# A change to a kernel

A Trainium2 kernel in Tile for eight cores. Each change is traced through the code before it is run; then its result is given, and at the end why.

## The inputs

From the reference program:

~~~python
D_MODEL = 1024
BATCH = 1
SEQ = 256
DEPTH = 2
CTX_LEN = 256
GRID_W = 64
EPS = 1e-6
NEG = -1e30
LB_FLOOR = 1e-30
ML_HEADS = 4
ML_HD = 96
ML_W = ML_HEADS * ML_HD
ML_CHUNK = 64
M_INIT = -1e30
HG_HEADS = 4
HG_DV = 64
HG_DK = 128
HG_W = HG_HEADS * HG_DV
HG_FW = HG_HEADS * HG_DK
HG_CHUNK = 32
DA_HEADS = 4
DA_HD = 48
DA_VD = 2 * DA_HD
DA_W = DA_HEADS * DA_VD
Q_BLOCK = 128
ROPE_BASE = 10000.0
D_MIX = ML_W + HG_W + DA_W
D_FF = ((8 * D_MODEL + 3 * 256 - 1) // (3 * 256)) * 256
IN_SIZES = (ML_W, ML_W, ML_W, ML_W, 2 * ML_HEADS, 2 * ML_HEADS,
            HG_FW, 2 * HG_FW, HG_W, HG_W,
            2 * DA_HEADS * DA_HD, 2 * DA_HEADS * DA_HD, DA_W)
D_IN = sum(IN_SIZES)
kernel_name = 'hybrid_mlstm_hgrn2_diffattn_dit_block'
_drawn_inputs = setup_float32
def setup_float32(seed: int = 0) -> dict:
    key = jax.random.key(0)
    ks = jax.random.split(key, 24)
    f32 = jnp.float32
    L = DEPTH
    D = D_MODEL
    def nrm(k, shape, s):
        return s * jax.random.normal(k, shape, f32)
    return {
        'x': nrm(ks[0], (BATCH, SEQ, D), 1.0),
        'c': nrm(ks[1], (BATCH, D), 1.0),
        'ctx': nrm(ks[2], (BATCH, CTX_LEN, D), 1.0),
        'c_ctx': nrm(ks[3], (D,), 1.0),
        'w_ada': nrm(ks[4], (L, D, 6 * D), 0.5 * D ** -0.5),
        'b_ada': nrm(ks[5], (L, 6 * D), 0.02),
        'g_pre_mix': 1.0 + nrm(ks[6], (L, D), 0.1),
        'g_post_mix': 1.0 + nrm(ks[7], (L, D), 0.1),
        'g_pre_ffn': 1.0 + nrm(ks[8], (L, D), 0.1),
        'g_post_ffn': 1.0 + nrm(ks[9], (L, D), 0.1),
        'w_in': nrm(ks[10], (L, D, D_IN), D ** -0.5),
        'b_in': nrm(ks[11], (L, D_IN), 0.02),
        'w_out': nrm(ks[12], (L, D_MIX, D), D_MIX ** -0.5),
        'ml_f_bias': jnp.linspace(3.0, 6.0, 2 * ML_HEADS, dtype=f32)[None] + nrm(ks[13], (L, 2 * ML_HEADS), 0.1),
        'ml_norm': 1.0 + nrm(ks[14], (L, ML_W), 0.1),
        'hg_lb': nrm(ks[15], (L, 2 * HG_FW), 1.0),
        'hg_norm': 1.0 + nrm(ks[16], (L, HG_W), 0.1),
        'da_lambda': nrm(ks[17], (L, 4, DA_HD), 0.1),
        'da_norm': 1.0 + nrm(ks[18], (L, DA_VD), 0.1),
        'w_ffn_gate': nrm(ks[19], (L, D, D_FF), D ** -0.5),
        'w_ffn_up': nrm(ks[20], (L, D, D_FF), D ** -0.5),
        'w_ffn_down': nrm(ks[21], (L, D_FF, D), D_FF ** -0.5),
    }
def setup_float32(seed=0):
    import zlib
    import numpy as np
    out = dict(_drawn_inputs(seed))
    spreads = {}
    factors = {}
    for name, (base, spread) in spreads.items():
        noise = np.random.default_rng([zlib.crc32(name.encode()), seed]).standard_normal(out[name].shape)
        drawn = base * np.exp(spread * noise) if base else spread * noise
        out[name] = jnp.asarray(drawn.astype(out[name].dtype))
    for name, factor in factors.items():
        out[name] = (out[name] * factor).astype(out[name].dtype)
    return out
def setup_inputs():
    return {k: jnp.asarray(v).astype(jnp.bfloat16) for k, v in setup_float32(0).items()}
~~~

## The kernel

This version passes the check below. Parts that the changes do not touch are left out, as marked.

~~~python
import math
import numpy as np
import ml_dtypes
import concourse.bass as bass
import concourse.tile as tile
from concourse import mybir
from concourse.kernels.custom_comms.mesh import (
    tile_mesh_allgather_device,
    tile_mesh_alltoall_device,
)
BF = mybir.dt.bfloat16
F32 = mybir.dt.float32
I8 = mybir.dt.int8
A = mybir.AluOpType
AF = mybir.ActivationFunctionType
AX = mybir.AxisListType
GROUPS = [list(range(8))]
EPS = 1e-6
NEG = -1e30
EXP_SET = "natural_log_exp_and_others"
SILU_SET = "silu_and_others"
CLAMP = -43.0
LN_S = -57.0 * math.log(2.0)
O_MQ, O_MK, O_MV, O_MO = 0, 384, 768, 1152
O_I, O_F = 1536, 1544
O_HQ, O_HF, O_HI, O_HG = 1552, 2064, 3088, 3344
O_DQ, O_DK, O_DV = 3600, 3984, 4368
LEVELS = (1, 2, 4, 8, 16, 32, 64)
C_MK, C_DK, C_MQ, C_DQ, C_HQ = 0, 96, 192, 288, 384
C_F, C_T, C_OG = 512, 768, 1028
N_WIN = 1188
T_MV, T_G, T_HI, T_DV = 0, 96, 100, 164
def input_shard_spec():
    full = ("core_a", "core_b", "hbm")
    return {
        "w_ada": (None, None, full),
        "b_ada": (None, full),
        "w_ffn_gate": (None, None, full),
        "w_ffn_up": (None, None, full),
        "w_ffn_down": (None, full, None),
    }
# ... lines 42 to 47 left out
    tri = np.stack([np.stack([suf[a], suf[b], pre[a], pre[b]], axis=1) for a, b in (dirs[0], dirs[1])], axis=0)
    lev = np.zeros((128, 2, 2, 7, 64), np.float32)
    for li, b in enumerate(LEVELS):
# ... lines 51 to 80 left out
        ident=np.eye(128).astype(bf), tri=tri.astype(bf), lev=lev.astype(bf), masks=masks.astype(bf),
        rope=rope_g, perm=perm.astype(bf), half=half_mask,
    )
def kernel(tc, ins, outs):
    nc = tc.nc
    V, S, G, PE, SP = nc.vector, nc.scalar, nc.gpsimd, nc.tensor, nc.sync
    out = outs[0]
    K = _consts()
# ... lines 89 to 103 left out
    ):
        cnt = [0]
        def T(shape, dt=F32, name=None):
            cnt[0] += 1
            nm = (name or "t") + str(cnt[0])
            return pers.tile(shape, dt, name=nm, tag=nm)
        def W(shape, dt, tag, bufs=None):
            cnt[0] += 1
            kw = {} if bufs is None else {"bufs": bufs}
            return work.tile(shape, dt, name=tag + str(cnt[0]), tag=tag, **kw)
        def PB(pool, shape, dt=F32):
            cnt[0] += 1
            return pool.tile(shape, dt, name="ps" + str(cnt[0]), tag=pool.name)
        turn = [0]
        def PS(shape, dt=F32):
            turn[0] += 1
            return PB((p_att, p_hg, p_g, p_att)[turn[0] % 4], shape, dt)
        def PT(shape, dt=BF):
            return PB(p_sm, shape, dt)
        S.preload_act_table_set(EXP_SET)
        wada = [pers.tile([128, 8, 768], BF, name="wada0", tag="ffn"), None]
# ... lines 125 to 127 left out
        S.dma_start(out=crow[0:8, :], in_=ins["c"][0].rearrange("(k p) -> k p", p=128))
        S.dma_start(out=crow[8:16, :], in_=ins["c_ctx"].rearrange("(k p) -> k p", p=128))
        ident = T([128, 128], BF, "ident")
        S.dma_start(out=ident[:], in_=nc.inline_tensor(K["ident"], name="c_ident")[:])
        rows = T([128, 128], BF, "rows")
        R_ADA = 64
        S.dma_start(out=rows[R_ADA:R_ADA + 12, :], in_=ins["b_ada"].rearrange("l (j p) -> (l j) p", p=128))
# ... lines 135 to 141 left out
        S.preload_act_table_set(EXP_SET)
        def warm(lhsT, n, rhs=None):
            ps = PS([128, 512])
            r = ident[:].unsqueeze(1).to_broadcast([128, 4, 128]) if rhs is None else rhs
            for _ in range(n):
                PE.matmul(ps[:, 0:r.free_size()], lhsT=lhsT, rhs=r, start=True, stop=True)
# ... lines 148 to 150 left out
        def win_seg(l, c, n, src):
            SP.dma_start(out=win[l][:, :, c:c + n], in_=ins["w_in"][l].rearrange("(k p) c -> p k c", p=128)[:, :, src])
        SEGS = dict(mv=(C_T + T_MV, 96, O_MV), hi=(C_T + T_HI, 64, O_HI), dv=(C_T + T_DV, 96, O_DV),
                    f0=(C_F, 128, O_HF), f1=(C_F + 128, 128, O_HF + 512), mk=(C_MK, 96, O_MK), mq=(C_MQ, 96, O_MQ), hq=(C_HQ, 128, O_HQ),
                    dk=(C_DK, 96, O_DK), dq=(C_DQ, 96, O_DQ), mo=(C_OG, 96, O_MO), hg=(C_OG + 96, 64, O_HG))
        def load_win(l, names, after=None):
            for nm in names:
                c, n, o = SEGS[nm]
                if after is not None:
                    G.tensor_copy(out=win[l][0:1, 0, c:c + 1], in_=after)
                win_seg(l, c, n, ds(sp_h * n + o, n))
        def load_wif(l):
            SP.dma_start(out=wif[:, l], in_=ins["w_in"][l].rearrange("(k p) c -> p k c", p=128)[:, :, O_I:O_I + 16])
        def win_gates(l):
            d = win[l]
            wv = wif[:, l].rearrange("p k (x q) -> p k x q", x=2)
            V.tensor_copy(out=d[:, :, C_T + T_G:C_T + T_G + 4:2], in_=wv[:, :, :, ds((1 - v_g) * 4 + v_h, 1)].rearrange("p k x q -> p k (x q)"))
            V.tensor_copy(out=d[:, :, C_T + T_G + 1:C_T + T_G + 4:2], in_=wv[:, :, :, ds(v_pid, 1)].rearrange("p k x q -> p k (x q)"))
        WIN_0 = ("mv", "hi")
        WIN_1 = ("dv", "f0", "f1", "mk", "mq", "hq", "dk", "dq", "mo", "hg")
        WIN_A = ("mv", "hi", "dv", "dk", "dq", "mk", "mq", "hq")
        WIN_B = ("mo", "hg", "f0", "f1")
        load_wif(0)
        load_win(0, WIN_0)
        BM, BD, BH, BV, BI, BFB, NB = 0, 384, 672, 1056, 1184, 1200, 1208
# ... lines 176 to 179 left out
        brow_all = pers.tile([1, 2, 4752], BF, name="brow_all", tag="wa")
# ... lines 181 to 183 left out
        def load_wout(l, after=None):
            w = ins["w_out"][l]
            wout.append(pers.tile([128, 4, 2, 1024], BF, name="wout%d" % l, tag="wout"))
            if after is not None:
                G.tensor_copy(out=wout[l][0:1, 0, :, 0], in_=after.to_broadcast([1, 2]))
                G.tensor_copy(out=wout[l][96:97, 0, 0, 0:1], in_=after)
                G.tensor_copy(out=wout[l][32:33, 0, 1, 0:1], in_=after)
            SP.dma_start(out=wout[l][0:96, :, 0, :], in_=w[0:384].rearrange("(h p) c -> p h c", p=96))
            hg = w[384:640].rearrange("(h p) c -> p h c", p=64)
            SP.dma_start(out=wout[l][96:128, :, 0, :], in_=hg[0:32])
            SP.dma_start(out=wout[l][0:32, :, 1, :], in_=hg[32:64])
            SP.dma_start(out=wout[l][32:128, :, 1, :], in_=w[640:1024].rearrange("(h p) c -> p h c", p=96))
        def load_ffn(l, after=None):
            ffn = pers.tile([128, 2 * 8 * 352 + 3 * 1024], BF, name="ffn%d" % l, tag="ffn")
            wg.append(ffn[:, 0:2816].rearrange("p (k c) -> p k c", k=8))
            wu.append(ffn[:, 2816:5632].rearrange("p (k c) -> p k c", k=8))
            wd.append(ffn[:, 5632:8704].rearrange("p (k c) -> p k c", k=3))
            if after is not None:
                for c in (0, 2816, 5632, 7680):
                    G.tensor_copy(out=ffn[0:1, c:c + 1], in_=after)
            SP.dma_start(out=wg[l], in_=ins["w_ffn_gate"][l].rearrange("(k p) c -> p k c", p=128))
            SP.dma_start(out=wu[l], in_=ins["w_ffn_up"][l].rearrange("(k p) c -> p k c", p=128))
            SP.dma_start(out=wd[l][:, 0:2, :], in_=ins["w_ffn_down"][l, 0:256].rearrange("(k p) c -> p k c", p=128))
            SP.dma_start(out=wd[l][0:96, 2, :], in_=ins["w_ffn_down"][l, 256:352])
# ... lines 208 to 212 left out
        S.activation(out=ce[:], in_=cv[:], func=AF.Exp, scale=-1.0)
# ... lines 214 to 255 left out
            SP.dma_start(out=tab['tri'][:], in_=nc.inline_tensor(K["tri"], name="c_tri")[ds(sp_g, 1)].rearrange("a p x t -> (a p) x t"))
# ... lines 257 to 263 left out
            SP.dma_start(out=tab['lev'][:], in_=nc.inline_tensor(K["lev"], name="c_lev")[:])
# ... lines 265 to 270 left out
        tri, rope, perm, hmask, lev, masks, xown = (tab[n] for n in ("tri", "rope", "perm", "hmask", "lev", "masks", "xown"))
# ... lines 272 to 306 left out
        neg_i = T([128, 128], BF, "negi")
# ... lines 308 to 337 left out
        wada[1] = pers.tile([128, 8, 768], BF, name="wada1", tag="wa")
# ... lines 339 to 372 left out
        def lower_bounds():
            p = PT([128, 256], F32)
            PE.matmul(p[:], lhsT=ones_bf[0:1, :], rhs=lbrow[:, 1].rearrange("a d c -> a (d c)"), start=True, stop=False)
            PE.matmul(p[:], lhsT=neg_row[:], rhs=lbrow[:, 0].rearrange("a d c -> a (d c)"), start=False, stop=True)
            o = T([128, 2, 256], F32, "lbo")
            e = W([128, 256], F32, "ta")
            d = W([128, 256], F32, "tb")
            V.tensor_copy(out=d[:], in_=p[:])
            S.activation(out=e[:], in_=d[:], func=AF.Abs)
            S.activation(out=e[:], in_=e[:], func=AF.Exp, scale=-1.0)
            S.activation(out=e[:], in_=e[:], func=AF.Ln, bias=1.0)
            V.scalar_tensor_tensor(out=o[:, 0], in0=d[:], scalar=0.0, in1=e[:], op0=A.min, op1=A.subtract)
            S.activation(out=o[:, 0], in_=o[:, 0], func=AF.Exp)
            V.tensor_scalar(out=o[:, 0], in0=o[:, 0], scalar1=1e-30, scalar2=None, op0=A.max)
            V.scalar_tensor_tensor(out=o[:, 1], in0=d[:], scalar=0.0, in1=e[:], op0=A.max, op1=A.add)
            V.tensor_scalar(out=o[:, 1], in0=o[:, 1], scalar1=-1.0, scalar2=LN_S, op0=A.mult, op1=A.add)
            v = o[:].rearrange("p x (d c) -> p x d c", d=2)
            return v[:, 0], v[:, 1]
# ... lines 391 to 394 left out
        def rstd_cols(dst, src, n):
            S.activation(out=dst, in_=src, func=AF.Ln, scale=1.0 / n, bias=eps_t[:])
            S.activation(out=dst, in_=dst, func=AF.Exp, scale=-0.5)
        xres = T([128, 8, 2, 32], F32, "xres")
        ENG = {mybir.EngineType.PE, mybir.EngineType.DVE, mybir.EngineType.Activation}
        def bsum(sq):
            pss = PB(p_sm, [128, 32])
            for k in range(8):
                PE.matmul(pss[:], lhsT=ones_bf[:], rhs=sq[:, k, :], start=(k == 0), stop=(k == 7))
            return pss
        def bsum_rstd(pss):
            r = W([128, 32], F32, "rstdw", 3)
            S.activation(out=r[:], in_=pss[:], func=AF.Ln, scale=1.0 / 1024, bias=eps_t[:])
            S.activation(out=r[:], in_=r[:], func=AF.Exp, scale=-0.5)
            return r[:].unsqueeze(1).to_broadcast([128, 8, 32])
        def sec(m, i):
            return m[:, :, i].unsqueeze(2).to_broadcast([128, 8, 32])
        def chain(z, gg, a, s, i, dst, n_warm=0):
            pz = PB(p_g, [128, 8, 32])
            z(pz)
            yield
            sq = W([128, 8, 32], BF, "sq", 2)
            S.activation(out=sq[:], in_=pz[:], func=AF.Square)
            zg = W([128, 8, 32], F32, "zg2", 2)
            V.tensor_tensor(out=zg[:], in0=pz[:], in1=sec(gg, i), op=A.mult)
            pss = bsum(sq)
            yield
            r = bsum_rstd(pss)
            V.tensor_tensor(out=zg[:], in0=zg[:], in1=r, op=A.mult)
            V.tensor_tensor(out=xres[:, :, i, :], in0=xres[:, :, i, :], in1=zg[:], op=A.add)
            if a is None:
                return
            yield
            sq = W([128, 8, 32], BF, "sq", 2)
            S.activation(out=sq[:], in_=xres[:, :, i, :], func=AF.Square)
            xg = W([128, 8, 32], F32, "zg2", 2)
            V.tensor_tensor(out=xg[:], in0=xres[:, :, i, :], in1=sec(a, i), op=A.mult)
            pss = bsum(sq)
            if n_warm:
                warm(ident[:], n_warm, flat3(sq[:]))
            yield
            r = bsum_rstd(pss)
            V.tensor_tensor(out=xg[:], in0=xg[:], in1=r, op=A.mult)
            h = W([128, 8, 32], BF, "h2")
            V.tensor_tensor(out=h[:], in0=xg[:], in1=sec(s, i), op=A.add)
            if n_warm:
                warm(ident[:], n_warm, flat3(h[:]))
            tile_mesh_allgather_device(tc, flat4(dst[:]), flat3(h[:]), "R p f -> S p R f", replica_groups=GROUPS)
            yield
        def run(*gens):
            for g in gens:
                for _ in g:
                    pass
        flat3 = lambda ap: ap.rearrange("p k t -> p (k t)")
        flat4 = lambda ap: ap.rearrange("p r k t -> p r (k t)")
        halls = {}
        def out_proj(l, i, ymix):
            m = mods[l]
            def z(pz):
                for j in range(8):
                    for x in range(8):
                        PE.matmul(pz[:, j, :], lhsT=wout[l][:, x // 2, x % 2, j * 128:j * 128 + 128], rhs=ymix[:, x // 2, x % 2, :],
                                  start=(x == 0), stop=(x == 7))
            halls[i] = W([128, 8, 8, 32], BF, ("q0", "q3")[i], 1)
            return chain(z, m["gg1"], m["a2"], m["s2"], i, halls[i], 8 if l == 1 else 6 * (1 - i))
        def ffn_steps(l, i):
            m = mods[l]
            hall = halls[i]
            act = W([128, 3, 256], BF, "act", 2)
            if l == 1:
                tc.keep_in_program_order(S.preload_act_table_set(SILU_SET))
            pgus = {}
            def gate_up(f):
                fw = 128 if f < 2 else 96
                pgus[f] = PB(p_att, [128, 2, 256])
                for x, wt in enumerate((wg[l], wu[l])):
                    for k in range(8):
                        PE.matmul(pgus[f][0:fw, x, :], lhsT=wt[:, k, f * 128:f * 128 + fw], rhs=hall[:, :, k, :], start=(k == 0), stop=(k == 7))
            sgs = {}
            def silu_pre(f):
                fw = 128 if f < 2 else 96
                sg = sgs[f] = W([128, 256], F32, "sg2", 2)[0:fw, :]
                gp = pgus[f][0:fw, 0, :]
                if l == 1:
                    S.activation(out=sg, in_=gp, func=AF.Silu)
                else:
                    V.tensor_scalar(out=sg, in0=gp, scalar1=CLAMP, scalar2=None, op0=A.max)
                    S.activation(out=sg, in_=sg, func=AF.Exp, scale=-1.0)
                    S.activation(out=sg, in_=sg, func=AF.Ln, bias=1.0)
                    S.activation(out=sg, in_=sg, func=AF.Exp, scale=-1.0)
            def silu_post(f):
                fw = 128 if f < 2 else 96
                if l == 0:
                    V.tensor_tensor(out=sgs[f], in0=sgs[f], in1=pgus[f][0:fw, 0, :], op=A.mult)
                V.tensor_tensor(out=act[0:fw, f, :], in0=sgs[f], in1=pgus[f][0:fw, 1, :], op=A.mult)
            zs = W([128, 8, 8, 32], BF, ("q1", "q4")[i], 1)
            pds = []
            def down(jj, q, fs):
                j = 2 * jj + q
                for f in fs:
                    fw = 128 if f < 2 else 96
                    PE.matmul(pds[jj][:, q, :], lhsT=wd[l][0:fw, f, j * 128:j * 128 + 128], rhs=act[0:fw, f, :], start=(f == 0), stop=(f == 2))
            def down_start():
                pds.extend(PB(p, [128, 2, 256]) for p in (p_hg, p_hg, p_g, p_att))
                for jj in range(4):
                    down(jj, 0, (0, 1))
            def down_end(jj):
                down(jj, 0, (2,))
                down(jj, 1, (0, 1, 2))
                src = pds[jj][:].rearrange("p j (r t) -> p r j t", t=32)
                if jj % 2 == 0:
                    V.tensor_copy(out=zs[:, :, 2 * jj:2 * jj + 2, :], in_=src)
                else:
                    S.activation(out=zs[:, :, 2 * jj:2 * jj + 2, :], in_=src, func=AF.Copy)
            def send():
                zr = zrs[i] = W([128, 8, 8, 32], BF, ("q2", "q5")[i], 1)
                if l == 1:
                    tc.keep_in_program_order(S.preload_act_table_set(EXP_SET))
                    warm(ident[:], 12, zs[:, :, 7, :])
                tile_mesh_alltoall_device(tc, flat4(zr[:]), flat4(zs[:]), replica_groups=GROUPS)
            return gate_up, silu_pre, silu_post, down_start, down_end, send, zs
        def ffn(l, i):
            gu, pre, post, start, end, send, _ = ffn_steps(l, i)
            gu(0), pre(0), gu(1), pre(1), post(0), gu(2), pre(2), post(1), post(2)
            start()
            for jj in range(4):
                end(jj)
            send()
        zrs = {}
        def ffn_out(l, i):
            def z(pz):
                for r in range(8):
                    PE.matmul(flat3(pz[:]), lhsT=ident[:], rhs=flat3(zrs[i][:, r]), start=(r == 0), stop=(r == 7))
            if l == 1:
                return chain(z, mods[l]["gg2"], None, None, i, None)
            halls[i] = W([128, 8, 8, 32], BF, ("q0", "q3")[i], 1)
            return chain(z, mods[l]["gg2"], mods[1]["a1"], mods[1]["s1"], i, halls[i])
        def next_input(i):
            src = halls[i][:].rearrange("p r k c -> p k r c")
            dst = hT0[:].rearrange("p k a (r c) -> p k a r c", c=32)
            for tile, g in ((1 + i, v_g), (3 * i, 1 - v_g)) if i == 1 else ((3 * i, 1 - v_g), (1 + i, v_g)):
                for kh in range(2):
                    kk = slice(4 * kh, 4 * kh + 4)
                    V.tensor_copy(out=dst[:, kk, tile], in_=src[:, kk, ds(g * 4, 4), :])
        def mixers(l, hT, after_projections=None):
# ... lines 540 to 544 left out
            def proj(pool, c, n, mov, nt):
                ps = PB(pool, [128, 512])
                for k in range(8):
                    PE.matmul(ps[0:n, 0:nt], lhsT=w[:, k, c:c + n], rhs=mov(k), start=(k == 0), stop=(k == 7))
                return ps
# ... lines 550 to 564 left out
            def rope_raw(ps, bias, n):
                raw = W([96, 512], BF, "draw")
                S.activation(out=raw[:, 0:n], in_=ps[0:96, 0:n], func=AF.Identity, bias=bias)
                return raw
            def roped(raw, n, m, r0, dst):
                pr = PB(p_hg, [128, 256])
                PE.matmul(pr[0:96, 0:m], lhsT=perm[:], rhs=raw[:, 0:m], start=True, stop=True)
                ta = W([96, 256], F32, "ta")
                V.tensor_tensor(out=ta[:, 0:m], in0=raw[:, 0:m], in1=rope[:, 0, r0:r0 + m], op=A.mult)
                tb = W([96, 256], F32, "tb")
                V.tensor_tensor(out=tb[:, 0:m], in0=pr[0:96, 0:m], in1=rope[:, 1, r0:r0 + m], op=A.mult)
                V.tensor_tensor(out=dst[:, 0:m], in0=ta[:, 0:m], in1=tb[:, 0:m], op=A.add)
                if m < n:
                    G.tensor_copy(out=dst[:, m:n], in_=raw[:, m:n])
            def p_t(a):
                ps = PB(p_att, [128, 260])
                for k in range(8):
                    PE.matmul(ps[:], lhsT=hT[:, k, a, :], rhs=w[:, k, C_T:C_T + 260], start=(k == 0), stop=False)
                PE.matmul(ps[:, T_G + 2:T_G + 4], lhsT=ones_bf[0:1, :], rhs=frow[:, l, :], start=False, stop=False)
                PE.matmul(ps[:], lhsT=ones_bf[0:1, :], rhs=trow[:, l, :], start=False, stop=True)
                V.tensor_copy(out=gsel[:, a, :], in_=ps[:, T_G:T_G + 4])
                S.activation(out=tm[:, a, :], in_=ps[:], func=AF.Copy)
            lfh = W([128, 2, 2, 4], BF, "lfh", 1)
            def log_forget():
                fx = gsel[:, :, 2:4]
                lf = W([128, 2, 4], F32, "lf", 1)
                t1 = W([128, 4, 2], F32, "gt1", 1)
                V.scalar_tensor_tensor(out=t1[:], in0=fx, scalar=-1.0, in1=fx, op0=A.mult, op1=A.max)
                S.activation(out=t1[:], in_=t1[:], func=AF.Exp, scale=-1.0)
                S.activation(out=t1[:], in_=t1[:], func=AF.Ln, bias=1.0)
                V.scalar_tensor_tensor(out=lf[:].rearrange("p d a -> p a d"), in0=fx, scalar=0.0, in1=t1[:], op0=A.min, op1=A.subtract)
                V.tensor_copy(out=lfh[:, 0], in_=lf[:])
                V.tensor_tensor(out=lfh[:, 1], in0=lf[:], in1=lfh[:, 0], op=A.subtract)
            def p_f(b):
                ps = PB(p_hg, [128, 2, 256])
                for q in range(2):
                    a = 2 * b + q
                    for k in range(8):
                        PE.matmul(ps[:, q, :], lhsT=hT[:, k, a, :], rhs=w[:, k, C_F:C_F + 256], start=(k == 0), stop=False)
                    PE.matmul(ps[:, q, :], lhsT=ones_bf[0:1, :], rhs=brow[:, l, BH + 128:BH + 384], start=False, stop=True)
                V.tensor_scalar(out=u[:, 2 * b:2 * b + 2].rearrange("p a d c -> p (a d c)"), in0=ps[:].rearrange("p a c -> p (a c)"),
                                scalar1=-80.0, scalar2=None, op0=A.max)
            bown = W([128, 2, 2], F32, "bown", 1)
            dgs = []
            def cum_forget():
                pb = PB(p_sm, [128, 2, 4])
                for x in range(2):
                    la = lfh[:, x, 0, :]
                    mmf(pb[:, 0, :], tri[:, 2, :], la, x == 0, False)
                    mmf(pb[:, 0, 2:3], ones_bf[:], la[:, 3:4], False, False)
                    mmf(pb[:, 0, 0:2], ones_bf[:], la[:, 3:4].to_broadcast([128, 2]), False, False)
                    mmf(pb[:, 0, 0:2], ones_bf[:], la[:, 2:3].to_broadcast([128, 2]), False, False)
                    mmf(pb[:, 0, 1:2], ones_bf[:], la[:, 0:1], False, x == 1)
                for x in range(2):
                    lb_ = lfh[:, x, 1, :]
                    mmf(pb[:, 1, :], tri[:, 3, :], lb_, x == 0, False)
                    mmf(pb[:, 1, 3:4], ones_bf[:], lb_[:, 2:3], False, False)
                    mmf(pb[:, 1, 1:2], ones_bf[:], lb_[:, 2:3], False, False)
                    mmf(pb[:, 1, 1:2], ones_bf[:], lb_[:, 3:4], False, x == 1)
                gg = W([128, 2, 4], F32, "gg", 1)
                V.tensor_tensor(out=gg[:], in0=gsel[:, :, 0:2].rearrange("p a d -> p d a"), in1=pb[:], op=A.subtract)
                V.tensor_copy(out=bown[:, :, 0:ns], in_=pb[:, :, 1:1 + ns])
                for d in range(2):
                    dg = W([128, 4, 128], F32, "pm")
                    V.tensor_tensor(out=dg[:], in0=ident_f[:].unsqueeze(1).to_broadcast([128, 4, 128]),
                                    in1=gg[:, d, :].unsqueeze(2).to_broadcast([128, 4, 128]), op=A.mult)
                    dgs.append(dg)
            def p_g2():
                for d in range(2):
                    pg = PB(p_g, [128, 512])
                    PE.matmul(pg[:], lhsT=ones_f[:], rhs=flat(dgs[d][:]), start=True, stop=True)
                    Gm.append(pg)
            half = lambda q: (lambda k: flat(hT[:, k, 2 * q:2 * q + 2, :]))
            raws = {}
            def p_mk(q):
                ps = proj(p_att, C_MK, 96, half(q), 256)
                S.activation(out=mk[:, 256 * q:256 * q + 256], in_=ps[0:96, 0:256], func=AF.Identity, bias=bcol(0))
            def p_mq():
                ps = proj(p_att, C_MQ, 96, mov_own, on)
                V.tensor_scalar(out=flat(mq[:, 0:ns]), in0=ps[0:96, 0:on], scalar1=bcol(2), scalar2=96.0 ** -0.5, op0=A.add, op1=A.mult)
            def p_dk(q):
                ps = proj(p_att, C_DK, 96, half(q), 256)
                if q == 0:
                    raws["k"] = rope_raw(ps, bcol(1), 256)
                else:
                    S.activation(out=dk[:, 256:512], in_=ps[0:96, 0:256], func=AF.Identity, bias=bcol(1))
            def p_hq():
                ps = proj(p_att, C_HQ, 128, mov_own, on)
                S.activation(out=hq, in_=ps[:, 0:on], func=AF.Identity, bias=bcol(3, 128))
            def p_dq():
                ps = proj(p_att, C_DQ, 96, mov_own, on)
                raws["q"] = rope_raw(ps, bcol(4), on)
            def rope_k():
                roped(raws["k"], 256, 256, 0, dk)
            def rope_q():
                roped(raws["q"], on, 128, 128, dq)
            def p_og():
                pog = PB(p_att, [128, 2, 160])
                for i in range(ns):
                    for k in range(8):
                        PE.matmul(pog[:, i, :], lhsT=hT[:, k, 1 + i, :], rhs=w[:, k, C_OG:C_OG + 160], start=(k == 0), stop=False)
                    PE.matmul(pog[:, i, :], lhsT=ones_bf[0:1, :], rhs=orow[:, l, :], start=False, stop=True)
                V.tensor_scalar(out=og[:, 0:ns], in0=pog[:, 0:ns], scalar1=CLAMP, scalar2=None, op0=A.max)
                S.activation(out=gt[:, 0:ns, 96:160], in_=pog[:, 0:ns, 96:160], func=AF.Copy)
            hq = W([128, 256], F32, "hq", 1)[:, 0:on]
            gt_ = {}
            def gates(x):
                if not gt_:
                    gt_["La"], gt_["Lp"] = W([128, 4, 2, 128], F32, "q2", 1), W([128, 4, 2, 128], F32, "q3", 1)
                    LKS = W([128, 2, 2, 4, 2, 128], BF, "zs", 1)
                    gt_["LK"] = LKS[:, 0]
                    gt_["LS"] = LKS[:, 1].rearrange("p x a d c -> p (x a d c)").rearrange("p (d x a c) -> p d x a c", d=2, x=2, a=4)
                sl = slice(2 * x, 2 * x + 2)
                two = lambda t: t[:, sl].rearrange("p a d c -> p (a d c)")
                La, Lp, LK, LS = gt_["La"], gt_["Lp"], gt_["LK"], gt_["LS"]
                S.activation(out=two(E_), in_=two(u), func=AF.Exp, scale=-1.0)
                S.activation(out=two(Lp), in_=two(E_), func=AF.Ln, scale=2.0 ** -57, bias=lns_t[:])
                if l == 0:
                    V.tensor_scalar(out=two(La), in0=two(E_), scalar1=1e-30, scalar2=None, op0=A.mult)
                    V.scalar_tensor_tensor(out=two(LK[:, 1]), in0=two(u), scalar=-LN_S, in1=two(Lp), op0=A.add, op1=A.add)
                else:
                    lb, ln1m = lbs["lb"], lbs["ln1m"]
                    V.tensor_tensor(out=La[:, sl], in0=E_[:, sl], in1=lb.unsqueeze(1).to_broadcast([128, 2, 2, 128]), op=A.mult)
                    G.tensor_tensor(out=u[:, sl], in0=u[:, sl], in1=ln1m.unsqueeze(1).to_broadcast([128, 2, 2, 128]), op=A.subtract)
                    V.tensor_tensor(out=two(LK[:, 1]), in0=two(u), in1=two(Lp), op=A.add)
                S.activation(out=two(La), in_=two(La), func=AF.Ln, scale=2.0 ** -57, bias=lns_t[:])
                V.tensor_tensor(out=two(LK[:, 0]), in0=two(La), in1=two(Lp), op=A.subtract)
                for d, g in ((0, 1 - v_g), (1, v_g)):
                    V.tensor_copy(out=LS[:, d, :, sl, :], in_=LK[:, :, sl, ds(g, 1), :].rearrange("p x a d c -> p x a (d c)"))
            def queries():
                for j in range(2):
                    V.tensor_scalar(out=dqj[:, j, 0:on], in0=dq[:, 0:on], scalar1=hmask[:, j:j + 1], scalar2=None, op0=A.mult)
                hqe = W([128, 256], F32, "ta")[:, 0:on]
                V.tensor_scalar(out=hqe, in0=hq, scalar1=CLAMP, scalar2=None, op0=A.max)
                S.activation(out=hqe, in_=hqe, func=AF.Exp, scale=-1.0)
                S.activation(out=hqe, in_=hqe, func=AF.Ln, bias=1.0)
                S.activation(out=hqe, in_=hqe, func=AF.Exp, scale=-1.0)
                V.tensor_tensor(out=flat(qs[:, 0:ns]), in0=hq, in1=hqe, op=A.mult)
            if l == 0:
                with tc.manual_schedule(engines={mybir.EngineType.PE}):
                    p_t(0), p_t(1), p_t(2), p_t(3), log_forget()
                    p_f(0), p_f(1), cum_forget(), gates(0)
                    p_mk(0), p_mk(1), p_g2(), gates(1), p_mq(), p_dk(0), p_dk(1), p_hq(), rope_k(), p_dq(), p_og(), rope_q()
            else:
                with tc.manual_schedule(engines=ENG):
                    p_t(0), p_t(1)
                    lbs["lb"], lbs["ln1m"] = lower_bounds()
                    p_f(0)
                    next_input(1)
                with tc.manual_schedule(engines={mybir.EngineType.PE}):
                    p_t(2), p_t(3), log_forget(), p_f(1), gates(0), cum_forget()
                    p_mk(0), p_mk(1), p_g2(), gates(1), p_mq(), p_dk(0), p_dk(1), p_hq(), rope_k(), p_dq(), p_og(), rope_q()
            queries()
            if after_projections is not None:
                after_projections()
            ocat = W([128, 2, 256], F32, "ocat", 1)
            ss = W([128, 2, 3], F32, "ss", 1)
            PARTS = ((0, 96), (96, 160), (160, 256))
            def out_part(i, x, po):
                lo, hi = PARTS[x]
                jk = W([128, 96], BF, "jk")
                S.activation(out=jk[:, 0:hi - lo], in_=po, func=AF.Square, scale=(hi - lo) ** -0.5, accum_out=ss[:, i, x:x + 1])
                V.tensor_copy(out=ocat[:, i, lo:hi], in_=po)
            def weighted_av(i, x, terms, v0, dv):
                pt = PB(p_att, [128, 4, 128])
                lo = min(t[1] for t in terms)
                for j in range(lo, 4):
                    use = [t for t in terms if t[1] <= j <= t[2]]
                    for n_, (av, _, _, dgm) in enumerate(use):
                        PE.matmul(pt[:, j, :], lhsT=av[:, j * 128:j * 128 + 128], rhs=dgm[:], start=(n_ == 0), stop=(n_ == len(use) - 1))
                aT = W([128, 4, 128], BF, "aT", 3)
                S.activation(out=aT[:, lo:4], in_=pt[:, lo:4], func=AF.Copy)
                yield
                po = PT([128, dv], F32)
                for j in range(lo, 4):
                    PE.matmul(po[:], lhsT=aT[:, j, :], rhs=tm[:, j, v0:v0 + dv], start=(j == lo), stop=(j == 3))
                out_part(i, x, po[:])
# ... lines 742 to 760 left out
            LK, LS = gt_["LK"], gt_["LS"]
            KA, KB = PB(p_hg, [128, 4, 128]), PB(p_hg, [128, 2, 128])
            LA, NA, LB, NB_ = LS[:, 0, 0], LS[:, 0, 1], LS[:, 1, 0], LS[:, 1, 1]
# ... lines 764 to 801 left out
            def mlstm_out(i):
                pS = PB(p_att, [128, 512])
                k0 = 256 * i
                PE.matmul(pS[:, k0:512], lhsT=mq[:, i, :], rhs=mk[:, k0:512], start=True, stop=True)
                terms = []
                for d in range(2):
                    dd = W([128, 512], BF, "dd", 3)
                    if i == 0:
                        lo, hi = 128 * d, 512
                        S.activation(out=dd[:, lo:hi], in_=Gm[d][:, lo:hi], func=AF.Exp, bias=nMx[:, d, i:i + 1])
                    else:
                        lo, hi = 256, 512 - 128 * d
                        S.activation(out=dd[:, 256:384], in_=dmc[d][:], func=AF.Exp, bias=nMx[:, d, i:i + 1])
                        if d == 0:
                            S.activation(out=dd[:, 384:512], in_=Gm[d][:, 384:512], func=AF.Exp, bias=nMx[:, d, i:i + 1])
                    av = W([128, 512], BF, "av", 4)
                    V.tensor_tensor_reduce(out=av[:, lo:hi], in0=pS[:, lo:hi], in1=dd[:, lo:hi], scale=1.0, scalar=0.0,
                                           op0=A.mult, op1=A.add, accum_out=den[:, d, i:i + 1])
                    dgm = W([128, 128], BF, "dgm", 4)
                    terms.append((av, lo // 128, hi // 128 - 1, dgm))
                V.tensor_tensor(out=emt[:, :, i], in0=den[:, :, i], in1=emt[:, :, i], op=A.max)
                V.scalar_tensor_tensor(out=den[:, :, i], in0=den[:, :, i], scalar=-1.0, in1=emt[:, :, i], op0=A.mult, op1=A.max)
                V.reciprocal(out=den[:, :, i], in_=den[:, :, i])
                for d in range(2):
                    V.tensor_scalar(out=terms[d][3][:], in0=ident[:], scalar1=den[:, d, i:i + 1], scalar2=None, op0=A.mult)
                run(weighted_av(i, 0, terms, T_MV, 96))
            def diff_out(i):
                k0 = 256 * i
                mx = W([128, 2], F32, "dmx")
                zs = W([128, 2], F32, "dzs")
                rz = W([128, 2], F32, "drz")
                terms = []
                for j in range(2):
                    pS = PB(p_att, [128, 512])
                    PE.matmul(pS[:, k0:512], lhsT=dqj[:, j, i * 128:i * 128 + 128], rhs=dk[:, k0:512], start=True, stop=True)
                    V.reduce_max(out=mx[:, j:j + 1], in_=pS[:, k0:512], axis=AX.X, negate=True)
                    e = W([128, 512], BF, "de", 4)
                    S.activation(out=e[:, k0:512], in_=pS[:, k0:512], func=AF.Exp, bias=mx[:, j:j + 1], accum_out=zs[:, j:j + 1])
                    dgm = W([128, 128], BF, "dgm", 4)
                    terms.append((e, k0 // 128, 3, dgm))
                yield
                V.reciprocal(out=rz[:], in_=zs[:])
                V.tensor_scalar(out=terms[0][3][:], in0=ident[:], scalar1=rz[:, 0:1], scalar2=None, op0=A.mult)
                V.tensor_scalar(out=terms[1][3][:], in0=ident[:], scalar1=rz[:, 1:2], scalar2=neglam[:, l:l + 1], op0=A.mult, op1=A.mult)
                yield from weighted_av(i, 2, terms, T_DV, 96)
            def hgrn_out(i):
                a = 1 + i
                X = [PB(p_hg, [128, 4, 128]) for _ in range(4)]
                for qk in (1, 0):
                    for d in range(2):
                        e = d if qk == 1 else 1 - d
                        for li, b in enumerate(LEVELS):
                            o = X[(0 if qk == 1 else 2) + li // 4][:, li % 4, :].rearrange("p (n e b) -> p n e b", e=2, b=b)[:, :, e, :]
                            has_l = not (qk == 1 and b == 1)
                            if has_l:
                                mmf(o, LK[:, 0, a, d, :], lev[:, d, qk, li, :].rearrange("p (n b) -> p n b", b=b), True, qk == 0)
                            if qk == 1:
                                ni = neg_i[:].rearrange("p (n e b) -> p n e b", e=2, b=b)[:, :, e, :]
                                mmf(o, LK[:, 1, a, d, :], ni, not has_l, True)
                mmf(X[1][:, 3, :], LK[:, 1, a, 0, :], neg_i[:], True, True)
                mmf(X[3][:, 3, :], LA[:, a, :], tri[:, 2, :], True, True)
                Xe = W([128, 16, 128], BF, "Xe")
                for t in range(4):
                    S.activation(out=Xe[:, 4 * t:4 * t + 4], in_=X[t][:], func=AF.Exp)
                V.tensor_tensor(out=Xe[:, 8:16], in0=Xe[:, 8:16], in1=qs[:, i].unsqueeze(1).to_broadcast([128, 8, 128]), op=A.mult)
                pm = W([128, 8, 128], BF, "pm")
                for hf in range(2):
                    P = PB(p_hg, [128, 4, 128])
                    for t in range(4):
                        li = 4 * hf + t
                        if li < 7:
                            mmf(P[:, t, :], Xe[:, li, :], Xe[:, 8 + li, :], True, True)
                        else:
                            mmf(P[:, t, :], Xe[:, 7, :], qs[:, i], True, False)
                            mmf(P[:, t, :], xR[:, i], qs[:, i], False, True)
                    V.tensor_tensor(out=pm[:, 4 * hf:4 * hf + 4], in0=P[:], in1=masks[:, 4 * hf:4 * hf + 4], op=A.mult)
                po = PT([128, 64], F32)
                for li in range(8):
                    mmf(po[:], pm[:, li, :], vv(a), li == 0, False)
                if i == 0:
                    mmf(po[:], Xe[:, 15, :], st[:, 0, :], False, False)
                    mmf(po[:], xR[:, 2], st[:, 1, :], False, True)
                else:
                    mmf(po[:], Xe[:, 15, :], st[:, 2, :], False, True)
                out_part(i, 1, po[:])
            rs = W([128, 2, 3], F32, "rs", 1)
            yb = W([128, 2, 256], BF, "yb", 1)
            def finish(i):
                rstd_cols(rs[:, i], ss[:, i], 1.0)
                for x, (lo, hi) in enumerate(PARTS):
                    gsrc = og[:, i, lo:hi] if x < 2 else gain[:, l, lo:hi]
                    V.scalar_tensor_tensor(out=yb[:, i, lo:hi], in0=ocat[:, i, lo:hi], scalar=rs[:, i, x:x + 1], in1=gsrc, op0=A.mult, op1=A.mult)
                pt = PB(p_att, [128, 2, 128], BF)
                for f in range(2):
                    PE.transpose(pt[:, f, :], yb[:, i, f * 128:f * 128 + 128], ident[:])
                ysend = ysends[(l + i) % 2]
                V.tensor_copy(out=ysend[:, ds(v_g * 4, 4), :, :].rearrange("p r f t -> p f r t"),
                              in_=pt[:].rearrange("p f (r t) -> p f r t", t=32))
                yrecv = W([128, 8, 2, 32], BF, "yrecv")
                if l == 1:
                    warm(ident[:], 3, ysend[:].rearrange("p r f t -> p (r f t)"))
                tile_mesh_alltoall_device(tc, yrecv[:].rearrange("p r f t -> p r (f t)"), ysend[:].rearrange("p r f t -> p r (f t)"),
                                          replica_groups=GROUPS)
                ymix = W([128, 4, 2, 32], BF, "ymix")
                G.tensor_copy(out=ymix[:].rearrange("p r f t -> p r (f t)"), in_=yrecv[:, ds(g_g * 4, 4)].rearrange("p r f t -> p r (f t)"))
                if l == 0 and i == 0:
                    load_win(1, WIN_A, yrecv[0:1, 0, 0, 0:1])
                return ymix
            o_ = og[:, 0:ns]
            S.activation(out=o_, in_=o_, func=AF.Exp, scale=-1.0)
            S.activation(out=o_, in_=o_, func=AF.Ln, bias=1.0)
            S.activation(out=o_, in_=o_, func=AF.Exp, scale=-1.0)
            V.tensor_tensor(out=o_, in0=o_, in1=gain[:, l, 0:160].unsqueeze(1).to_broadcast([128, ns, 160]), op=A.mult)
            V.tensor_tensor(out=og[:, 0:ns, 96:160], in0=og[:, 0:ns, 96:160], in1=gt[:, 0:ns, 96:160], op=A.mult)
            mlstm_out(0)
            hgrn_out(0)
            run(diff_out(0))
            y_lat = finish(0)
            if ns == 1:
                return run(out_proj(1, 0, y_lat))
            mlstm_out(1)
            hgrn_out(1)
            lat = out_proj(0, 0, y_lat)
            with tc.manual_schedule(engines=ENG):
                diff = diff_out(1)
                next(diff), next(lat), next(diff), next(lat), next(lat)
                run(diff)
                y_ctx = finish(1)
                run(lat)
                return y_ctx
        ENG = {mybir.EngineType.PE, mybir.EngineType.DVE, mybir.EngineType.Activation}
        mods = [mod0, None]
        def prepare_next():
            p_x = PT([128, 8, 64])
            for k in range(8):
                PE.transpose(p_x[:, k, :], xown[:, k * 128:(k + 1) * 128], ident[0:64, 0:64])
            V.tensor_copy(out=xres[:].rearrange("p k s i -> p (k s i)"), in_=p_x[:].rearrange("p k t -> p (k t)"))
            small_rows()
            mods[1] = ada(1)
            win[1] = pers.tile([128, 8, N_WIN], BF, name="win1", tag="wa")
            win_gates(1)
        def next_weights():
            load_wout(1, hT0[0:1, 0, 2, 0:1])
            load_ffn(1, hT0[0:1, 0, 2, 0:1])
        y_ctx = mixers(0, hT0, prepare_next)
        with tc.manual_schedule(engines=ENG):
            ctx = out_proj(0, 1, y_ctx)
            gu, pre, post, start, end, send, _ = ffn_steps(0, 0)
            next(ctx), next(ctx)
            gu(0), next(ctx), next(ctx), gu(1), next(ctx)
            load_win(1, WIN_B, halls[0][0:1, 0, 0, 0:1])
            pre(0), gu(2), pre(1), post(0)
            gu_c, pre_c, post_c, start_c, end_c, send_c, zr_c = ffn_steps(0, 1)
            pre(2), post(1), gu_c(0), post(2), start(), pre_c(0)
            end(0), end(1), end(2), end(3), send()
            lat = ffn_out(0, 0)
            gu_c(1), post_c(0), pre_c(1), gu_c(2), post_c(1), pre_c(2), next(lat), next(lat)
            post_c(2), start_c(), next(lat), end_c(0), end_c(1), next(lat), end_c(2), end_c(3), send_c(), next(lat)
            warm(ident[:], 12, zr_c[:, :, 7, :])
            ctx = ffn_out(0, 1)
            next(ctx), next(ctx)
            warm(ident[:], 8, zr_c[:, :, 7, :])
            next(ctx), next(ctx)
# ... lines 965 to 983 left out
~~~

## The check

Each version is built for the chip and then run in the instruction-level simulator with its race detector on. The run must end, and the outputs must be finite and agree with the reference within bounds. A version can fail by a data race, a semaphore race, a deadlock, NaN or inf, wrong values, a read of memory that it has not written, or a refusal by the build. The simulator fills memory that was never written with NaN and refuses most reads of bytes that still belong to an earlier tile. Tile gives a tile its slot at its first write; tiles of one tag take their slots in the order in which the code first writes them, while other ready work may be reordered; a deadlock over slots is found when the kernel is built.

## Change 1, to the kernel above

~~~diff
--- before.py
+++ after.py
@@ -431,14 +431,14 @@
             V.tensor_tensor(out=xg[:], in0=xres[:, :, i, :], in1=sec(a, i), op=A.mult)
             pss = bsum(sq)
             if n_warm:
-                warm(ident[:], n_warm, flat3(sq[:]))
+                warm(ident[:], 6, flat3(sq[:]))
             yield
             r = bsum_rstd(pss)
             V.tensor_tensor(out=xg[:], in0=xg[:], in1=r, op=A.mult)
             h = W([128, 8, 32], BF, "h2")
             V.tensor_tensor(out=h[:], in0=xg[:], in1=sec(s, i), op=A.add)
             if n_warm:
-                warm(ident[:], n_warm, flat3(h[:]))
+                warm(ident[:], max(0, n_warm - 6), flat3(h[:]))
             tile_mesh_allgather_device(tc, flat4(dst[:]), flat3(h[:]), "R p f -> S p R f", replica_groups=GROUPS)
             yield
         def run(*gens):
@@ -456,7 +456,7 @@
                         PE.matmul(pz[:, j, :], lhsT=wout[l][:, x // 2, x % 2, j * 128:j * 128 + 128], rhs=ymix[:, x // 2, x % 2, :],
                                   start=(x == 0), stop=(x == 7))
             halls[i] = W([128, 8, 8, 32], BF, ("q0", "q3")[i], 1)
-            return chain(z, m["gg1"], m["a2"], m["s2"], i, halls[i], 8 if l == 1 else 6 * (1 - i))
+            return chain(z, m["gg1"], m["a2"], m["s2"], i, halls[i], 14 if l == 1 else 6 * (1 - i))
         def ffn_steps(l, i):
             m = mods[l]
             hall = halls[i]
@@ -691,6 +691,27 @@
                 V.tensor_tensor(out=two(LK[:, 0]), in0=two(La), in1=two(Lp), op=A.subtract)
                 for d, g in ((0, 1 - v_g), (1, v_g)):
                     V.tensor_copy(out=LS[:, d, :, sl, :], in_=LK[:, :, sl, ds(g, 1), :].rearrange("p x a d c -> p x a (d c)"))
+            Xes = {}
+            def levels(i):
+                a = 1 + i
+                LK, LA = gt_["LK"], gt_["LS"][:, 0, 0]
+                X = [PB(p_hg, [128, 4, 128]) for _ in range(4)]
+                for qk in (1, 0):
+                    for d in range(2):
+                        e = d if qk == 1 else 1 - d
+                        for li, b in enumerate(LEVELS):
+                            o = X[(0 if qk == 1 else 2) + li // 4][:, li % 4, :].rearrange("p (n e b) -> p n e b", e=2, b=b)[:, :, e, :]
+                            has_l = not (qk == 1 and b == 1)
+                            if has_l:
+                                mmf(o, LK[:, 0, a, d, :], lev[:, d, qk, li, :].rearrange("p (n b) -> p n b", b=b), True, qk == 0)
+                            if qk == 1:
+                                ni = neg_i[:].rearrange("p (n e b) -> p n e b", e=2, b=b)[:, :, e, :]
+                                mmf(o, LK[:, 1, a, d, :], ni, not has_l, True)
+                mmf(X[1][:, 3, :], LK[:, 1, a, 0, :], neg_i[:], True, True)
+                mmf(X[3][:, 3, :], LA[:, a, :], tri[:, 2, :], True, True)
+                Xe = Xes[i] = W([128, 16, 128], BF, "Xe")
+                for t in range(4):
+                    S.activation(out=Xe[:, 4 * t:4 * t + 4], in_=X[t][:], func=AF.Exp)
             def queries():
                 for j in range(2):
                     V.tensor_scalar(out=dqj[:, j, 0:on], in0=dq[:, 0:on], scalar1=hmask[:, j:j + 1], scalar2=None, op0=A.mult)
@@ -704,16 +725,17 @@
                 with tc.manual_schedule(engines={mybir.EngineType.PE}):
                     p_t(0), p_t(1), p_t(2), p_t(3), log_forget()
                     p_f(0), p_f(1), cum_forget(), gates(0)
-                    p_mk(0), p_mk(1), p_g2(), gates(1), p_mq(), p_dk(0), p_dk(1), p_hq(), rope_k(), p_dq(), p_og(), rope_q()
+                    p_mk(0), p_mk(1), p_g2(), gates(1), p_hq(), levels(0), p_mq(), p_dk(0), p_dk(1), rope_k(), p_dq(), p_og(), rope_q(), levels(1)
             else:
                 with tc.manual_schedule(engines=ENG):
                     p_t(0), p_t(1)
+                    next_input(1)
+                    p_f(0)
                     lbs["lb"], lbs["ln1m"] = lower_bounds()
-                    p_f(0)
-                    next_input(1)
                 with tc.manual_schedule(engines={mybir.EngineType.PE}):
                     p_t(2), p_t(3), log_forget(), p_f(1), gates(0), cum_forget()
-                    p_mk(0), p_mk(1), p_g2(), gates(1), p_mq(), p_dk(0), p_dk(1), p_hq(), rope_k(), p_dq(), p_og(), rope_q()
+                    p_hq(), p_og(), p_mq(), p_g2(), gates(1), levels(0)
+                    p_mk(0), p_mk(1), p_dk(0), p_dk(1), rope_k(), p_dq(), rope_q()
             queries()
             if after_projections is not None:
                 after_projections()
@@ -845,24 +867,7 @@
                 V.tensor_scalar(out=terms[1][3][:], in0=ident[:], scalar1=rz[:, 1:2], scalar2=neglam[:, l:l + 1], op0=A.mult, op1=A.mult)
                 yield from weighted_av(i, 2, terms, T_DV, 96)
             def hgrn_out(i):
-                a = 1 + i
-                X = [PB(p_hg, [128, 4, 128]) for _ in range(4)]
-                for qk in (1, 0):
-                    for d in range(2):
-                        e = d if qk == 1 else 1 - d
-                        for li, b in enumerate(LEVELS):
-                            o = X[(0 if qk == 1 else 2) + li // 4][:, li % 4, :].rearrange("p (n e b) -> p n e b", e=2, b=b)[:, :, e, :]
-                            has_l = not (qk == 1 and b == 1)
-                            if has_l:
-                                mmf(o, LK[:, 0, a, d, :], lev[:, d, qk, li, :].rearrange("p (n b) -> p n b", b=b), True, qk == 0)
-                            if qk == 1:
-                                ni = neg_i[:].rearrange("p (n e b) -> p n e b", e=2, b=b)[:, :, e, :]
-                                mmf(o, LK[:, 1, a, d, :], ni, not has_l, True)
-                mmf(X[1][:, 3, :], LK[:, 1, a, 0, :], neg_i[:], True, True)
-                mmf(X[3][:, 3, :], LA[:, a, :], tri[:, 2, :], True, True)
-                Xe = W([128, 16, 128], BF, "Xe")
-                for t in range(4):
-                    S.activation(out=Xe[:, 4 * t:4 * t + 4], in_=X[t][:], func=AF.Exp)
+                a, Xe = 1 + i, Xes[i]
                 V.tensor_tensor(out=Xe[:, 8:16], in0=Xe[:, 8:16], in1=qs[:, i].unsqueeze(1).to_broadcast([128, 8, 128]), op=A.mult)
                 pm = W([128, 8, 128], BF, "pm")
                 for hf in range(2):
@@ -875,6 +880,7 @@
                             mmf(P[:, t, :], Xe[:, 7, :], qs[:, i], True, False)
                             mmf(P[:, t, :], xR[:, i], qs[:, i], False, True)
                     V.tensor_tensor(out=pm[:, 4 * hf:4 * hf + 4], in0=P[:], in1=masks[:, 4 * hf:4 * hf + 4], op=A.mult)
+                yield
                 po = PT([128, 64], F32)
                 for li in range(8):
                     mmf(po[:], pm[:, li, :], vv(a), li == 0, False)
@@ -914,17 +920,16 @@
             V.tensor_tensor(out=o_, in0=o_, in1=gain[:, l, 0:160].unsqueeze(1).to_broadcast([128, ns, 160]), op=A.mult)
             V.tensor_tensor(out=og[:, 0:ns, 96:160], in0=og[:, 0:ns, 96:160], in1=gt[:, 0:ns, 96:160], op=A.mult)
             mlstm_out(0)
-            hgrn_out(0)
+            run(hgrn_out(0))
             run(diff_out(0))
             y_lat = finish(0)
             if ns == 1:
                 return run(out_proj(1, 0, y_lat))
             mlstm_out(1)
-            hgrn_out(1)
             lat = out_proj(0, 0, y_lat)
             with tc.manual_schedule(engines=ENG):
-                diff = diff_out(1)
-                next(diff), next(lat), next(diff), next(lat), next(lat)
+                diff, hgrn = diff_out(1), hgrn_out(1)
+                next(hgrn), next(diff), next(lat), run(hgrn), next(diff), next(lat), next(lat)
                 run(diff)
                 y_ctx = finish(1)
                 run(lat)
~~~

### Trace

1. The diff, hunk by hunk.
 - `chain`: the warm count after the second square becomes 6, and after `h` it becomes `max(0, n_warm - 6)`. Touches `PS` tiles, no live data.
 - `out_proj`: `n_warm` for l=1 goes from 8 to 14.
 - `levels(i)` is new: four `p_hg` banks `X`, then an `Xe` tile (tag "Xe", 4 KiB a partition) kept in `Xes[i]`.
 - Projection order. l=0: `p_hq(), levels(0)` come after `gates(1)`, with `levels(1)` at the end. l=1: `next_input(1)` and `lower_bounds()` swap around `p_f(0)`; `p_hq`, `p_og`, `p_mq` go early; `levels(0)` follows `gates(1)`.
 - `hgrn_out` loses the level block, takes `Xes[i]`, and becomes a generator with one `yield` before `po`.
 - Tail: `run(hgrn_out(0))`; `hgrn_out(1)` moves into the ENG schedule, interleaved with `diff` and `lat`.

2. Warm counts. l=1: 6, then 14-6 = 8. l=0, i=0: 6, then 0. l=0, i=1: `n_warm` is 0 and `if n_warm` skips both. The right operand has 8*32 = 256 columns, half a bank. With n=0, does `PS` make a tile that blocks a pool? The loop `for _ in range(n)` runs no matmul, so the tile has no first write and takes no slot; it has no reader either. `turn` still advances once, so later `PS` pool choices are as before. How the builder treats a tile without accesses is not printed, and no printed line turns it into a fault.

3. Names in `levels`. `gt_["LK"]` is created in the first `gates` call, and both orders put `gates(0)` and `gates(1)` before `levels(0)`. i=0 reads a=1, written by `gates(0)` (slice 0:2). i=1 reads a=2, written by `gates(1)` (slice 2:4). `gt_["LS"][:, 0, 0]` equals the later `LA = LS[:, 0, 0]`, shape [p, a, c]. `lev`, `tri` and `neg_i` are kernel-scope tiles traced before `mixers`. `mmf` is already used by `cum_forget`. Whether lines 764 to 801 rewrite `LS` in place is left out; the two names there beginning with N look like inputs, and nothing printed writes them after `gates`.

4. The accumulation inside X. Each pair is `mmf(o, LK[:,0]..., True, qk == 0)` followed at once by the `neg_i` matmul with start False when `has_l`. For b=1, qk=1 there is only the start=True matmul. The Trainium skill's PSUM page says a `first_mm` clears bits over the whole bank and not the data. Only an open group could be harmed, and each two-matmul group closes before the next opens. The PE issues this in program order under the manual schedule, and PSUM writes land in issue order. The last two matmuls write column blocks `X[1][:, 3]` and `X[3][:, 3]`; li runs 0..6, so blocks 0..3 and 0..2 are used by the loop and block 3 of X[1] and X[3] is free. All 4x128 columns are written before the four exps.

5. `p_hg` slots. Before `levels(0)` the users are `p_f(0)` and `p_f(1)`, released by `V.tensor_scalar(out=u...)`. Four X tiles are requested, as the old code did in one go, so the pool already serves that pattern. `X[1]` stays open until the end while X[2] and X[3] are filled, so the pool has at least 3 banks. X is released by the exps into Xe. `rope_k` and `rope_q` take `p_hg` after that in l=0, and `KA`, `KB` come later still. In l=1 ropes also follow. No holder waits on a later PE instruction, provided the exp has an Xe slot.

6. That slot is the question: does l=0 need two live Xe tiles? `levels(0)` writes `Xes[0]`, last read by `hgrn_out(0)`; `levels(1)` writes `Xes[1]` before that. So two slots of tag "Xe" are live. Earlier, one sufficed. With one slot the exp of `levels(1)` waits for `hgrn_out(0)`. X then keeps its `p_hg` banks, and `KA`, `KB` and the `P` tiles of `hgrn_out(0)` cannot get theirs: a cycle found at build. `W(..., "Xe")` passes no `bufs`, so the count is the default of `work`, whose creation lies in left-out lines 89 to 103.
 
7. What printed lines say of that default. Some tags that need only one slot spell it out: "lf", "gt1", "gg", "bown", "ocat", "rs", "yb" all pass 1, including very small tiles, which would be pointless under a default of 1. Against that, "sq", "zg2", "act" and "sg2" pass 2. `dgs` keeps two "pm" tiles between `cum_forget` and `p_g2` without a count, which is natural with two, though one would still progress since DVE is not fixed there. The evidence favours two, without settling it. With two, the space for the second Xe is already reserved and SBUF does not grow.

8. `next_input(1)` ahead of `p_f(0)`. It reads `halls[1]`, traced earlier since the old code read it two calls later with no hook between. It writes tiles 2 and 3 of `hT0`; `p_t(0)`, `p_t(1)` and `p_f(0)` read tiles 0 and 1. On the fixed DVE order the evacuation of `p_f(0)` now waits for the allgather, whose sources are earlier instructions; only time is lost. `lower_bounds()` is still traced before `gates(0)` looks up `lbs["lb"]`. Its `e` and `d` take "ta"/"tb", next used by `roped`. `La` and `Lp` reuse "q2" and "q3"; "q3" is `halls[1]`, whose last printed reader `next_input(1)` precedes `gates(0)`.

9. l=1 early projections. `p_hq`, `p_og` and `p_mq` read the own tile (a=1 for `p_og`), whose input is needed by `p_t(1)` anyway. Their outputs `hq`, `og`, `gt`, `mq` are read only in `queries` or later. `raws["k"]` is still consumed by `rope_k` before `p_dq` writes the next "draw". The win segments they need are tracked DMA writes.

10. Generator form. `run(hgrn_out(0))` exhausts both parts. In the ENG block `next(hgrn)` does the Xe product, two P tiles and pm; `next(diff)` the scores; `next(lat)` pz on `p_g`; `run(hgrn)` takes `po` from `p_sm` and evacuates it in `out_part`. Does `po` clash with `pss`? `pss` is traced in the second `next(lat)`, after that evacuation, and `bsum_rstd` reads it in the third, before `run(diff)` asks for its own `po`. The PE waits at pz for the first exchange, started by `finish(0)` and depending on nothing later. `out_part(1, 1, ...)` fills `ss[:, 1, 1]` and `ocat` before `finish(1)`.

11. Removed order. The level matmuls no longer follow `mlstm_out`; `Gm` sits in `p_g`, untouched by X. `xR` and `st` are read where they were, after the left-out lines that form them. Operand kinds are unchanged from the moved block.

12. Weighing. Values, reads and PSUM order close on printed lines. The riskiest new access is `Xes[1]` written while `Xes[0]` is live. It is safe if the `work` default is at least two, which the explicit 1s suggest, and a build-time deadlock if it is one. The forecast is a pass, with deadlock as the main alternative.

Verdict before the run: it passes the check (chance of passing: 73 in 100).

### Result

The version deadlocked.

~~~text
concourse.bass_interp.DeadlockException: Deadlock detected!
Tile win1_906 (needed by I-907, InstTensorCopy from kernel.py::167) is waiting for a slot of tag 'wa' of pool 'pers' (bufs=1); all of that tag's slots are held by wada1_400.
Tile ps105_620 (needed by I-651, InstMatmult from kernel.py::564) is waiting for a slot of tag 'p_hg' of pool 'p_hg' (bufs=2); all of that tag's slots are held by ps103_618, ps104_619.
Tile dd193_1111 (needed by I-1112, InstActivation from kernel.py::836) is waiting for a slot of tag 'dd' of pool 'work' (bufs=3); all of that tag's slots are held by dd158_970, dd161_975, dd190_1105.
If the tiles on a line above must be live at the same time, raise bufs= for their tag or give some of them another tag.
Core 0, ins I-652, InstMatmult from kernel.py::564 deadlocked waiting for instruction I-651, InstMatmult from kernel.py::564 to start in instruction I-652
Core 0, ins I-653, InstMatmult from kernel.py::564 deadlocked waiting for instruction I-652, InstMatmult from kernel.py::564 to start in instruction I-653
Core 0, ins I-657, InstMatmult from kernel.py::564 deadlocked waiting for instruction I-656, InstMatmult from kernels/tile_own_e
~~~

## Trying a fix

The second tile line of the message is the root: tag `p_hg` has bufs=2, `ps103_618` and `ps104_619` hold both slots, and `ps105_620` waits at I-651. The line of `mmf` is likely kernel.py::564. In `levels(0)` these are `X[0]`, `X[1]` and `X[2]`. `X[1][:, 3, :]` is written only after the loop has filled `X[2]` and `X[3]`. `hgrn_out` stood outside a manual schedule, so that ready matmul could run earlier. The change put `levels` under one that fixes PE order: `X[1]` never completes, and its exp cannot free it. The `wa` and `dd` lines are likely later waits; the tail is cut. A repair must finish and read the first pair before the second opens, in `levels` itself, which both `levels(0)` and `levels(1)` use. Two `Xe` tiles also overlap, so their count is stated.

~~~diff
--- before.py
+++ after.py
@@ -696,4 +696,5 @@
                 a = 1 + i
                 LK, LA = gt_["LK"], gt_["LS"][:, 0, 0]
+                Xe = Xes[i] = W([128, 16, 128], BF, "Xe", 2)
                 X = [PB(p_hg, [128, 4, 128]) for _ in range(4)]
                 for qk in (1, 0):
@@ -708,9 +709,10 @@
                                 ni = neg_i[:].rearrange("p (n e b) -> p n e b", e=2, b=b)[:, :, e, :]
                                 mmf(o, LK[:, 1, a, d, :], ni, not has_l, True)
-                mmf(X[1][:, 3, :], LK[:, 1, a, 0, :], neg_i[:], True, True)
-                mmf(X[3][:, 3, :], LA[:, a, :], tri[:, 2, :], True, True)
-                Xe = Xes[i] = W([128, 16, 128], BF, "Xe")
-                for t in range(4):
-                    S.activation(out=Xe[:, 4 * t:4 * t + 4], in_=X[t][:], func=AF.Exp)
+                    if qk == 1:
+                        mmf(X[1][:, 3, :], LK[:, 1, a, 0, :], neg_i[:], True, True)
+                    else:
+                        mmf(X[3][:, 3, :], LA[:, a, :], tri[:, 2, :], True, True)
+                    for t in ((0, 1) if qk == 1 else (2, 3)):
+                        S.activation(out=Xe[:, 4 * t:4 * t + 4], in_=X[t][:], func=AF.Exp)
             def queries():
                 for j in range(2):
~~~

Each pass over `qk` now opens two `p_hg` tiles, completes them and reads them, so `X[2]` and `X[3]` reuse the slots of `X[0]` and `X[1]`. Values and groups stay the same. The explicit 2 for `Xe` covers `Xes[0]` and `Xes[1]`; if the default of `work` is 1, it costs 4 KiB a partition and may not fit. The other risk is a hidden slot cycle in the reordered second layer or the tail. Both look smaller than the chance of a pass. Chance of passing: 80 in 100.

The patched version passed the check.

The run confirms that the patch cures the fault; the patched version was not run on a chip. It gives up no part of the change. The try's "In `levels(0)` these are `X[0]`, `X[1]` and `X[2]`" is false: they are `X[1]`, `X[2]` and `X[3]`, since `X[0]` can be freed. Its "A repair must finish and read the first pair before the second opens" is stricter than the need: it is enough that `X[1]` is complete, and its slot can be freed, before the first write of `X[3]`. That I-651 is a matmul of `mmf` rests on left-out lines. The explicit 2 for `Xe` was not tested alone.

## Why change 1 failed

With two slots, the qk=1 pass fills `X[0]` and `X[1]`. All writes of `X[0]` are then done, so its exp can free a slot for `X[2]`. `X[3]` is first written at qk=0, d=0, li=4. `X[2]` cannot give it a slot, since its d=1 writes come after that one; `X[1]` cannot either, since its last matmul stands behind the whole loop.

The numbers fit. If the four tiles end at 620 and the matmuls begin at I-621, the qk=1 pass has 2 * 13 = 26 and four more precede li=4. I-651 is then the first write of `X[3]`.

All three calls of `levels` sit in a `tc.manual_schedule` that fixes the PE order. The old `hgrn_out` was called outside any, where the ready matmul could be placed earlier. The repair puts that matmul before qk=0, with the same values.

On a chip. The build stops while the instructions are being ordered, so no program exists and nothing reaches a chip.

The trace in hindsight. Step 5 failed. It noted that "`X[1]` stays open until the end while X[2] and X[3] are filled" and concluded "so the pool has at least 3 banks", taking the old code's pass as a pool size. The old call was not in a manual schedule; the trace never compared the two. The step's close, "No holder waits on a later PE instruction", is false as well: `X[1]` waits for its own last matmul.

The message gives the size. Before the run, printed code and the Trainium skill's PSUM page, with eight banks per partition, only bound it, each tile being padded to one bank. `p_att` needs two: `pre(1)` precedes `post(0)` on a fixed DVE. `p_sm` needs at least one. `p_g` needs two: the `dd` order puts the last read of `Gm[0]` after the write of `Gm[1]`. That leaves at most three for `p_hg`, and `down_start` holds two at once, so a size of two could not be ruled out.

Step 6's deadlock over tag "Xe" is not the one reported. The patched version keeps two Xe tiles live with an explicit count of 2, so its pass does not settle the default of `work`. Step 12 named the right class with the wrong tag.

To carry over. When a block that uses more tiles of a tag than the pool has slots moves into a manual schedule, check in the fixed order that nothing a tile's release waits for, a last write or a last read, stands behind the first write of the tile that needs its slot. A pass without that fixed order does not show the pool's size.
